# A change to a kernel

A Trainium2 kernel in raw Bass. Each change is traced through the code before it is run; then its result is given, and at the end why.

## The inputs

From the reference program:

~~~python
D_MODEL = 1024
BATCH = 1
SEQ = 256
DEPTH = 4
N_MIXERS = 3
CHUNK = 64
LN_EPS = 1e-5
RMS_EPS = 1e-6
L2_EPS = 1e-6
DN_ALPHA = (2 * DEPTH) ** 0.25
DN_BETA = (8 * DEPTH) ** -0.25
D_FF = ((8 * D_MODEL + 3 * 256 - 1) // (3 * 256)) * 256
GDN_DK = 128
GDN_DV = 128
GDN_HEADS = D_MODEL // GDN_DK
GDN_KEY = GDN_HEADS * GDN_DK
GDN_VAL = GDN_HEADS * GDN_DV
GDN_CONV = 4
GDN_QKV = 2 * GDN_KEY + GDN_VAL
GDN_IN = GDN_QKV + GDN_VAL + 2 * GDN_HEADS
HGRN_DK = 128
HGRN_HEADS = D_MODEL // HGRN_DK
HGRN_DV = D_MODEL // HGRN_HEADS
HGRN_IN = 4 * D_MODEL
GLA_HEADS = 4
GLA_KEY = D_MODEL // 2
GLA_DK = GLA_KEY // GLA_HEADS
GLA_VAL = D_MODEL
GLA_DV = GLA_VAL // GLA_HEADS
GLA_RANK = 16
GLA_TAU = 16.0
GLA_IN = 2 * GLA_KEY + 2 * GLA_VAL + GLA_RANK
N_GDN = (DEPTH + 2) // 3
N_HGRN = (DEPTH + 1) // 3
N_GLA = DEPTH // 3
F32 = jnp.float32
DEPTH_2 = 2
GROUP_WIDTH = D_MODEL // 4
HEAD_DIM = 64
N_HEADS_GROUP = GROUP_WIDTH // HEAD_DIM
D_MIX = 4 * GROUP_WIDTH
MOBA_TOPK = 3
def setup_inputs(seed=0):
    out = dict(first_inputs(seed))
    for name, value in second_inputs(seed + 1).items():
        if name != "x":
            out[name + "_2"] = value
    return out
def setup_inputs(seed=0):
    import zlib
    import numpy as np
    out = dict(_drawn_inputs(seed))
    spreads = {}
    factors = {'gdn_norm_w': 7.412,
     'hgrn_lb_logits': 8.0,
     'hgrn_norm_w': 8.0,
     'gla_b_gk': 6.282,
     'gla_norm_w': 8.0,
     'ssm_conv_b_2': 4.29,
     'ffn_conv_b_2': 3.595}
    for name, (base, spread) in spreads.items():
        noise = np.random.default_rng([zlib.crc32(name.encode()), seed]).standard_normal(out[name].shape)
        drawn = base * np.exp(spread * noise) if base else spread * noise
        out[name] = __import__('jax').numpy.asarray(drawn.astype(out[name].dtype))
    for name, factor in factors.items():
        out[name] = (out[name] * factor).astype(out[name].dtype)
    return out
~~~

## The kernel

This version passes the check below. Parts that the changes do not touch are left out, as marked.

~~~python
from contextlib import ExitStack
import numpy as np
import concourse.bass as bass
from concourse import mybir
F32 = mybir.dt.float32
F32R = mybir.dt.float32r
I32 = mybir.dt.int32
U32 = mybir.dt.uint32
ACT = mybir.ActivationFunctionType
ALU = mybir.AluOpType
AX = mybir.AxisListType
P = 128
T = 256
# ... lines 14 to 21 left out
HI = 3
# ... lines 23 to 52 left out
    def tick(self, *key):
        self._value()
        self.n += 1
        loop = self.book.loop
        if key:
            self.book.marks[(self.name,) + key] = (self.n, loop and loop.name)
        return self.sem, 1
    def name_also(self, *key):
        self.book.marks[(self.name,) + key] = (self.n, None)
    def at(self, *key, ago=0):
        n, name = self.book.marks.get((self.name,) + key, (1, None))
        if name is not None:
            stride = self.book.strides.get((name, self.name), 0)
            loop = self.book.loop
            if loop is not None and loop.name == name:
                return self.sem, (n - ago * stride) + loop.i * stride
            n += stride * (self.book.strides.get((name, "count"), 1) - 1)
        return self.sem, n
# ... lines 71 to 74 left out
        self.book, self.eng, self.name, self.count = book, eng, name, count
# ... lines 76 to 89 left out
class Psum:
# ... lines 91 to 93 left out
    def claim(self, pe, *key, bank=None):
        b = self.next % 8 if bank is None else bank
        self.next += bank is None
        if self.uses[b]:
            pe.wait_ge(*self.book.marks.get(("free", b, self.uses[b]), (self.sem, 1)))
        self.uses[b] += 1
        self.where[key] = b, self.uses[b]
        return self.banks[b]
    def bank(self, *key):
        return self.banks[self.where[key][0]]
    def release(self, signal, *key):
        self.book.marks[("free",) + self.where[key]] = signal.sem, signal.n
def units_in(kind):
    if kind == "gdn":
        u = [(4096, 16, "pair8", "ba", 0)]
        u += [(256 * i, 256, "cm", "conv", 2 * i) for i in range(12)]
        u += [(3072 + 256 * i, 256, "cm", "gate", 2 * i) for i in range(4)]
    elif kind == "hgrn":
        u = [(1024 + 256 * i, 256, "cm", "f", 2 * i) for i in range(4)]
        u += [(256 * i, 256, "cm", "qsilu", 2 * i) for i in range(4)]
        u += [(2048 + 256 * i, 256, "tok", "v", i) for i in range(4)]
        u += [(3072 + 256 * i, 256, "cm", "gate", 2 * i) for i in range(4)]
    elif kind == "gla":
        u = [(3072, 16, "row16", "gk", 0)]
        u += [(256 * i, 256, "cm", "qscaled", 2 * i) for i in range(2)]
        u += [(512 + 256 * i, 256, "cm", "k", 2 * i) for i in range(2)]
        u += [(1024 + 256 * i, 256, "tok", "v", i) for i in range(4)]
        u += [(2048 + 256 * i, 256, "cm", "gate", 2 * i) for i in range(4)]
    else:
        mla, sb, ssm = 768, 1120, 1888
        u = [(ssm + 768, 4, "row4", "dt", 0)]
        u += [(ssm + 256 + 256 * i, 256, "cm", "xbc", 2 * i) for i in range(2)]
        u += [(0, 256, "cm", "plain", 0), (256, 256, "cm", "plain", 2), (512, 256, "tok", "vmoba", 0)]
        u += [(mla, 192, "cq", "cq", 0), (mla + 192, 160, "ckv", "ckv", 0)]
        u += [(sb, 256, "cm", "plain", 10), (sb + 256, 256, "cm", "plain", 12), (sb + 512, 256, "tok", "vsb", 0)]
        u += [(ssm, 256, "cm", "z", 0)]
    return u
# ... lines 131 to 136 left out
def build(nc, A, out, book, layers=len(CHAIN), debug=None):
    book.restart()
    with ExitStack() as ctx:
# ... lines 140 to 148 left out
        def signal(name):
# ... lines 150 to 154 left out
        pj = sb("pj", [P, 32, T])
# ... lines 156 to 162 left out
        rows = sb("rows", [16, 6, T])
# ... lines 164 to 185 left out
        def flat(ap):
            return ap[:, :, :].rearrange("p a b -> p (a b)") if len(ap.shape) == 3 else ap
        lt = mats[:, 0:8, :]
        at = mats[:, 8:16, :]
# ... lines 190 to 196 left out
        decayed_sum = flat(inv[:, 16:32, :])
# ... lines 198 to 208 left out
        wgk2 = flat(dec)[0:16, 0:512]
# ... lines 210 to 213 left out
        def pj2(i):
            return flat(pj[:, i:i + 2, :])
# ... lines 216 to 230 left out
        def level_diff(lv, heads):
            return flat(ct if lv % 2 == 0 else sq)[:, 0:heads * T].rearrange("p (n c) -> p n c", c=2 << lv)
# ... lines 233 to 239 left out
        gk_loaded = sem("gk_loaded")
        pool_setup, dve_setup, act_setup, pe_setup = map(signal, ("pool_setup", "dve_setup", "act_setup", "pe_setup"))
        pe_unit = signal("pe_unit")
# ... lines 243 to 249 stand in the diff
        pe_filler = signal("pe_filler")
        pe_out, act_out = map(signal, ("pe_out", "act_out"))
        psum = Psum(book, banks, out_stored)
        sizes = []
        for kind, _ in CHAIN[:layers]:
            sizes += [KT * w for _, w, *_ in units_in(kind)] + [SLOT] * (4 + 3 * F_STEPS)
# ... lines 256 to 267 left out
        for row, name in ((R_MIXG, "mix_ln_g"), (R_MIXB, "mix_ln_b"), (R_FFNG, "ffn_ln_g"), (R_FFNB, "ffn_ln_b")):
            param_rows(PT_LN, row, tiles_of(A[name]))
        for l in range(2):
            param_rows(PT_CONV + l, 0, tiles_of(A["gdn_conv_w"][l]))
        for row, name in ((R_RMSMIX, "mix_norm_g_2"), (R_RMSFFN, "ffn_norm_g_2"), (R_LB, "hgrn_lb_logits"),
                          (R_GDN, "gdn_norm_w"), (R_HGRN, "hgrn_norm_w"), (R_GLA, "gla_norm_w"), (R_BGK, "gla_b_gk"),
                          (R_CONVB, "ssm_conv_b_2"), (R_SSMG, "ssm_norm_g_2"), (R_KVG, "mla_kv_norm_g_2")):
            param_rows(PT_MISC, row, tiles_of(A[name]))
        param_rows(PT_MISC, R_QG0, A["mla_q_norm_g_2"][:, 0:P])
        param_rows(PT_MISC, R_QG1, A["mla_q_norm_g_2"][:, P:P + 64], 64)
        for half in range(2):
            param_rows(PT_MISC, R_MOBAG, A["moba_qk_g_2"].rearrange("l a c -> (l a) c"), 64, 64 * half)
            d = A["ssm_d_2"].rearrange("l (a b) -> (l a) b", b=2)[:, half:half + 1].rearrange("r (b c) -> r b c", b=1)
            PARAM_LOADS.append((stage[R_SSMD:R_SSMD + 4, PT_MISC * P + 64 * half:PT_MISC * P + 64 * half + 64]
                                .rearrange("r (b c) -> r b c", c=1), d.to_broadcast([4, 64, 1])))
        param_rows(PT_MISC, R_MLAG, A["mla_qk_g_2"].rearrange("l a c -> (l a) c"), 96)
        param_rows(PT_MISC, R_HEADG, A["head_out_g_2"].rearrange("l m (a b) c -> (l m a) (b c)", b=2))
        for l in range(2):
            param_rows(PT_SSM, 16 * l, tiles_of(A["ssm_conv_w_2"][l]))
        taps = A["ffn_conv_w_2"].rearrange("l j (t c) -> (l j t) c", c=P)
# ... lines 288 to 299 left out
        def _(pe):
# ... lines 301 to 332 left out
            def project(layer, kind, parts_ready):
                nonlocal unit
                for n, (c0, w, how, name, idx) in enumerate(units_in(kind)):
# ... lines 336 to 341 left out
                            "cq": [(left, 0, P, ALL), (b[0:64, T:2 * T], P, 64, ALL)],
                            "ckv": [(left, 0, P, ALL), (b[0:96, T:2 * T], 64, 96, ALL)],
                            "tok": [(left, 0, T, slice(0, HALF)), (right, 0, T, slice(HALF, T))]}[how]
# ... lines 345 to 350 stand in the diff
                    b = psum.claim(pe, "out", layer, n)
                    products(unit, [(b[:, 0:T], 0, P, ALL), (b[:, T:2 * T], P, P, ALL)], KT, T, (xh, xl),
                             **(mixed(layer) if n == 0 else {}))\
                        .then_inc(*pe_unit.tick("out", layer, n))
                    unit += 1
            def mixed(layer):
                act_sig, dve_sig = {"gdn": (act_gdn, dve_gdn), "four": (act_four, dve_four)}\
                    .get(CHAIN[layer][0], (act_gla, dve_gla))
# ... lines 359 to 442 left out
            def gdn(layer):
                for g in range(8):
                    b = psum.claim(pe, "qk2", layer, g)
                    pe.wait_ge(*act_gdn.at("square", layer, g))
                    nc.tensor.matmul(b[:, :], ones[:, :], gsq(g), start=True, stop=True).then_inc(*pe_gdn.tick("qk2", layer, g))
                b = psum.claim(pe, "tok", layer)
                pe.wait_ge(*dve_gdn.at("rows", layer))
# ... lines 450 to 452 left out
                m.then_inc(*pe_gdn.tick("tok", layer))
                for g in range(4):
                    b = psum.claim(pe, "v", layer, g)
                    pe.wait_ge(*act_proj.at("conv", layer, 11))
# ... lines 457 to 460 left out
                    m.then_inc(*pe_gdn.tick("v", layer, g))
                for h in range(8):
# ... lines 463 to 465 left out
                    m.then_inc(*pe_gdn.tick("bcast", layer, h))
# ... lines 467 to 471 left out
                for lv in range(1, 7):
                    for g in range(4):
# ... lines 474 to 479 left out
                        m.then_inc(*pe_gdn.tick("cx", layer, lv, g))
# ... lines 481 to 488 left out
                for g in range(2):
# ... lines 490 to 494 left out
                    m.then_inc(*pe_gdn.tick("u0", layer, g))
                for g in range(2):
# ... lines 497 to 501 left out
                    m.then_inc(*pe_gdn.tick("lu", layer, g))
                for g in range(2):
# ... lines 504 to 509 left out
                    m.then_inc(*pe_gdn.tick("u1", layer, g))
                for g in range(4):
# ... lines 512 to 515 left out
                    m.then_inc(*pe_gdn.tick("o", layer, g))
                    if g:
                        head_norm(layer, g - 1, act_gdn, pe_gdn, False)
                head_norm(layer, 3, act_gdn, pe_gdn, False)
            def gdn_scores(layer, h):
                pe.wait_ge(*dve_gdn.at("kbeta", layer, h))
                b = psum.claim(pe, "kk", layer, h)
                causal(b, pj[:, 8 + h, :], sq[:, h, :]).then_inc(*pe_gdn.tick("kk", layer, h))
                b = psum.claim(pe, "qk", layer, h)
                causal(b, pj[:, 8 + h, :], pj[:, h, :]).then_inc(*pe_gdn.tick("qk", layer, h))
            def gdn_transpose(layer, lv, g):
# ... lines 527 to 530 left out
                m.then_inc(*pe_gdn.tick("transposed", layer, lv, g))
            def gdn_correct(layer, lv, g):
# ... lines 533 to 542 left out
                m.then_inc(*pe_gdn.tick("z", layer, lv, g))
            def head_norm(layer, g, act_sig, pe_sig, both):
                b = psum.claim(pe, "o2", layer, g)
                pe.wait_ge(*act_sig.at("o2", layer, g))
                if both:
                    nc.tensor.matmul(b[:, 0:T], ones[:, :], sq[:, 2 * g, :], start=True, stop=False)
                    m = nc.tensor.matmul(b[:, 0:T], ones[:, :], sq[:, 2 * g + 1, :], start=False, stop=True)
# ... lines 550 to 568 stand in the diff
                    if lv >= 0 and FILL[kind + " level"]:
                        stay_awake(FILL[kind + " level"])
                    if lv >= 0:
                        pe.wait_ge(*dve_gla.at("decayed", layer, lv))
                    src = at_level(lv)
                    for g in range(heads // 2):
# ... lines 575 to 579 left out
                        m.then_inc(*pe_gla.tick("level", layer, lv, g))
                pe.wait_ge(*dve_gla.at("decayed", layer, 7))
                src = at_level(7)
                for g in range(heads // 4):
# ... lines 584 to 588 left out
                    m.then_inc(*pe_gla.tick("cross", layer, g))
                for g in range(4):
                    b = psum.claim(pe, "o", layer, g)
                    pe.wait_ge(*dve_gla.at("causal", layer))
                    for j in (2 * g, 2 * g + 1):
                        m = values(b[:, (j % 2) * T:(j % 2 + 1) * T], vb[:, 0, j * P:(j + 1) * P],
                                   vb[:, 1, j * P:(j + 1) * P], at[:, j if kind == "hgrn" else j // 2, :])
                    m.then_inc(*pe_gla.tick("o", layer, g))
                    if g:
                        head_norm(layer, g - 1, act_gla, pe_gla, kind == "gla")
                head_norm(layer, 3, act_gla, pe_gla, kind == "gla")
            def four(layer):
# ... lines 601 to 634 left out
                pe.wait_ge(*dve_four.at("rows", layer))
# ... lines 636 to 640 left out
                pe.wait_ge(*act_proj.at("xbc", layer, 1))
# ... lines 642 to 645 left out
                for g in range(2):
# ... lines 647 to 653 left out
                    causal(b, pj[r, 20, :], pj[r, 21, :]).then_inc(*pe_four.tick("bc", layer, g))
# ... lines 655 to 663 left out
                for h in range(4):
                    b = psum.claim(pe, "z", layer, h)
                    r = slice(64 * (h % 2), 64 * (h % 2) + 64)
                    causal(b, pj[r, 12 + h // 2, :], pj[r, 10 + h // 2, :]).then_inc(*pe_four.tick("z", layer, h))
# ... lines 668 to 730 left out
            for layer, (kind, _) in enumerate(CHAIN[:layers]):
# ... lines 732 to 745 left out
                else:
# ... lines 747 to 751 left out
                    gdn(layer) if kind == "gdn" else gla(layer, kind)
# ... lines 753 to 773 left out
        def _(sp):
            unit = 0
            def load(dst, src, i=None):
                nonlocal unit
                if unit >= RING:
                    sp.wait_ge(*of_unit(pe_unit, unit - RING, i))
                sp.dma_start(dst, src).then_inc(w_loaded[unit % RING], 16)
# ... lines 781 to 784 left out
            for dst, src in IN_LOADS:
                sp.dma_start(dst, src, allow_slow_non_contiguous=True).then_inc(in_loaded, 16)
            sp.wait_ge(*pool_setup.at("stage"))
            for dst, src in PARAM_LOADS:
                sp.dma_start(dst, src, allow_slow_non_contiguous=True).then_inc(param_loaded, 16)
            for layer, (kind, l) in enumerate(CHAIN[:layers]):
                w_in, w_out = {"gdn": ("gdn_w_in", "gdn_w_out"), "hgrn": ("hgrn_w_in", "hgrn_w_out"),
                               "gla": ("gla_w_in", "gla_w_out"), "four": ("w_in_2", "w_out_2")}[kind]
                for n, (c0, width, *_) in enumerate(units_in(kind)):
                    load(*columns(A[w_in], l, c0, width))
                if kind == "four":
                    sp.wait_ge(*(pe_gdn.at("o", layer - 1, 3) if layer == DEPTH else pe_four.at("o", layer - 1, 2)))
                    for dst, src in ((mlaw[:, 0:384], A["mla_w_uq_2"][l, 0:P, :]), (mlaw[0:64, 384:768], A["mla_w_uq_2"][l, P:P + 64, :]),
                                     (mlaw[:, 768:1280], A["mla_w_ukv_2"][l, :, :])):
                        sp.dma_start(dst, src).then_inc(mla_loaded, 16)
                if kind == "gla":
                    sp.wait_ge(*pe_gdn.at("o", 0, 3))
                    sp.dma_start(wgk2, A["gla_w_gk2"][l, :, :]).then_inc(gk_loaded, 16)
                for n in range(4):
                    load(*columns(A[w_out], l, 256 * n, 256))
                f_in, f_out, fl = (A["ffn_w_in"], A["ffn_w_down"], layer) if layer < DEPTH else \
                    (A["ffn_w_in_2"], A["ffn_w_out_2"], l)
                F = F_TILES * P
                w_up = f_in[fl, :, :].rearrange("(k p) n -> p k n", p=P)
# ... lines 809 to 824 left out
                with Loop(book, sp, f"ffn{layer}", F_PAIRS) as i:
# ... lines 826 to 829 left out
            for g in range(4):
                sp.wait_ge(*act_out.at("final", g))
                k = 2 * g
                for t in range(2):
                    sp.dma_start(out[0, t * HALF:(t + 1) * HALF, k * P:(k + 2) * P], yt[:, t, k * P:(k + 2) * P]).then_inc(out_stored, 16)
            sp.wait_ge(out_stored, 16 * 8)
        @block.gpsimd
        def _(pool):
# ... lines 838 to 883 left out
            def split(count, i=None):
                nonlocal unit
                for _ in range(min(count, len(sizes) - unit)):
                    part = slice(sizes[unit] * DVE_SHARE // 8, sizes[unit])
                    pool.wait_ge(*of_unit(dve_hi, unit, i))
                    g.tensor_tensor(w_lo[:, unit % RING, part], ring[:, unit % RING, part], w_hi[:, unit % HI, part], ALU.subtract).then_inc(*pool_lo.tick())
                    unit += 1
            def rest(layer, count):
                nonlocal unit
                split(4 + 2 + RING)
                u0 = unit
                with Loop(book, pool, f"ffn{layer}", F_PAIRS) as i:
# ... lines 896 to 904 stand in the diff
                for h in range(8):
                    pool.wait_ge(*act_gdn.at("decay", layer, h))
                    d = dec[:, h % 2, :]
                    g.tensor_tensor(d, d, incl[:, :], ALU.mult).then_inc(*pool_gdn.tick("decay", layer, h))
                for lv in range(7):
                    for q in range(4):
                        t, h0 = q // 2, 4 * (q % 2)
                        pool.wait_ge(*(dve_gdn.at("lt", layer, h0 + 3) if lv == 0 else
                                       dve_gdn.at("XT", layer, 0, q) if lv == 1 else pe_gdn.at("cx", layer, lv - 1, q)))
                        g.tensor_tensor(ct[:, 4 * q:4 * q + 4, :], lt[:, h0:h0 + 4, t * T:t * T + HALF],
                                        level[:, lv:lv + 1, :].to_broadcast([P, 4, HALF]), ALU.mult)\
                            .then_inc(*pool_gdn.tick("masked", layer, lv, q))
                rest(layer, HI)
        @block.scalar
        def _(act):
# ... lines 920 to 950 left out
            def project(layer, kind, l):
                for n, (c0, w, how, name, idx) in enumerate(units_in(kind)):
# ... lines 953 to 955 left out
                    if name in ("conv", "xbc"):
                        act.wait_ge(*dve_conv.at("conv", layer, idx // 2))
                        if name == "conv":
                            run(s, pj2(idx), pj2(idx), ACT.Silu, "conv", layer, idx // 2)
                        else:
                            for c in (idx, idx + 1):
                                run(s, pj[:, 18 + c, :], pj[:, 18 + c, :], ACT.Silu, "xbc", layer, idx // 2,
                                    bias=par(PT_MISC * P + R_CONVB + l * 4 + c))
                        continue
                    act.wait_ge(*pe_unit.at("unit", layer, n))
                    if name == "ba":
                        run(s, rows[0:8, 2:4, :].rearrange("p a n -> p (a n)"), b[0:8, :], ACT.Copy, "ba", layer)
                    elif name == "gate":
                        run(s, pj2(24 + idx), b[:, :], ACT.Silu, "gate", layer, idx)
                    elif name == "f":
                        run(s, pj2(8 + idx), b[:, :], ACT.Copy, "f", layer, idx)
                    elif name == "qsilu":
                        run(s, pj2(idx), b[:, :], ACT.Silu, "q", layer, idx)
                    elif name in ("v", "vmoba", "vsb"):
                        c = {"v": T * idx, "vmoba": 0, "vsb": 2 * T}[name]
                        run(s, vb[:, :, c:c + T], b[:, :].rearrange("p (t n) -> p t n", t=2), ACT.Copy, name, layer, idx)
                    elif name == "gk":
                        run(s, rows[0:16, 4, :], b[0:16, 0:T], ACT.Copy, "gk", layer)
                    elif name == "qscaled":
                        run(s, pj2(idx), b[:, :], ACT.Copy, "q", layer, idx, scale=128.0 ** -0.5)
                    elif name == "k":
                        run(s, pj2(4 + idx), b[:, :], ACT.Copy, "k", layer, idx)
                    elif name == "dt":
                        run(s, rows[0:4, 2, :], b[0:4, 0:T], ACT.Copy, "dt", layer)
                    elif name == "plain":
                        run(s, pj2(idx), b[:, :], ACT.Copy, "plain", layer, idx)
                    elif name == "cq":
                        run(s, pj[:, 6, :], b[:, 0:T], ACT.Copy)
                        run(s, pj[0:64, 7, :], b[0:64, T:2 * T], ACT.Copy, "cq", layer)
                    elif name == "ckv":
                        run(s, pj[:, 8, :], b[:, 0:T], ACT.Copy)
                        run(s, yb_t[64:96, 4:8, :], b[64:96, T:2 * T].rearrange("p (a n) -> p a n", a=1).to_broadcast([32, 4, T]),
                            ACT.Copy, "ckv", layer)
# ... lines 994 to 999 stand in the diff
                act.wait_ge(*pe_norm.at("square", n))
                rstd(act_norm, stat[:, 0, 0:T], psum.bank("square", n)[:, 0:T], ("square", n), 1.0, eps, "rstd", n)
            def high_parts(n, biases=None):
# ... lines 1003 to 1055 left out
            def gdn(layer, l):
# ... lines 1057 to 1060 left out
                log1p_exp(s, rows[0:8, 4:6, :].rearrange("p a n -> p (a n)"), rows[0:8, 2:4, :].rearrange("p a n -> p (a n)"),
# ... lines 1062 to 1064 left out
                run(s, rows[0:8, 1, :], rows[0:8, 1, :], ACT.Exp, "beta", layer)
                for g in range(8):
                    act.wait_ge(*pe_gdn.at("qk2", layer, g))
                    if g >= 4:
                        act.wait_ge(*dve_gdn.at("unit", layer, g - 4))
                    rstd(s, stat[:, g % 4, :], psum.bank("qk2", layer, g)[:, :], ("qk2", layer, g), 1.0, C_RMS_EPS,
                         "rstd", layer, "qk", g, bias=const[:, C_QSCALE:C_QSCALE + 1] if g < 4 else None)
                for h in range(8):
                    act.wait_ge(*dve_gdn.at("difference", layer, h))
                    d = dec[:, h % 2, :]
                    run(s, d, d, ACT.Exp, "decay", layer, h)
                def transposed(lv, g):
                    act.wait_ge(*pe_gdn.at("transposed", layer, lv, g))
# ... lines 1078 to 1082 left out
                for lv in range(1, 7):
                    for g in range(4):
                        act.wait_ge(*pe_gdn.at("cx", layer, lv, g))
# ... lines 1086 to 1092 left out
                        transposed(lv, 3)
                for what, t in (("u0", 0), ("u1", 1)):
                    for g in range(2):
                        act.wait_ge(*pe_gdn.at(what, layer, g))
# ... lines 1097 to 1103 stand in the diff
                if kind == "hgrn":
                    act.wait_ge(*dve_gla.at("logits", layer))
                    run(s, flat(lbs[:, 0:4]), flat(lbs[:, 0:4]), ACT.Exp, "exp logits", layer)
                    act.wait_ge(*dve_gla.at("bounds", layer))
                    run(s, flat(lbs[:, 4:6]), flat(lbs[:, 4:6]), ACT.Ln, "log bounds", layer)
                else:
                    for g in range(2):
                        act.wait_ge(*pe_gla.at("gk", layer, g))
                        b = psum.bank("gk", layer, g)
                        for j in range(2):
                            c = 2 * g + j
                            run(s, pj[:, 8 + c, :], b[:, j * T:(j + 1) * T], ACT.Identity, "gk", layer, g,
                                bias=par(PT_MISC * P + R_BGK + c))
                        psum.release(s, "gk", layer, g)
                f = flat(pj[:, 8:8 + heads, :])
                act.wait_ge(*(act_proj.at("f", layer, 6) if kind == "hgrn" else s.now()))
                run(s, flat(ct)[:, 0:n], f, ACT.Abs)
                act.wait_ge(*s.now())
                run(s, flat(ct)[:, 0:n], flat(ct)[:, 0:n], ACT.Exp, scale=-1.0)
                act.wait_ge(*s.now())
                run(s, flat(sq)[:, 0:n], flat(ct)[:, 0:n], ACT.Ln, "log1p f", layer, bias=1.0)
                if kind == "hgrn":
                    act.wait_ge(*dve_gla.at("log k", layer))
                    for h in range(8):
                        run(s, yb_t[:, h, :], ct_t[:, h, :], ACT.Exp, "k", layer, bias=lbs[:, 5, h:h + 1])
                    act.wait_ge(*dve_gla.at("f against bound", layer))
                    run(s, flat(sq), flat(sq), ACT.Abs)
                    act.wait_ge(*s.now())
                    run(s, flat(sq), flat(sq), ACT.Exp, scale=-1.0)
                    act.wait_ge(*s.now())
# ... lines 1134 to 1141 stand in the diff
                head_norms(layer, s, pe_gla, dve_gla, kind == "gla", 1.0 / (128 if kind == "hgrn" else 256))
            def four(layer, l):
                s = act_four
                run(s, flat(sq[:, 0:3, :])[:, 0:T], pj[:, 6, :], ACT.Square)
                run(s, sq[0:64, 1, :], pj[0:64, 7, :], ACT.Square)
                run(s, sq[:, 2, :], pj[:, 8, :], ACT.Square, "csq", layer)
# ... lines 1148 to 1150 left out
                log1p_exp(s, rows[0:4, 3, :], rows[0:4, 2, :], "log1p dt", layer)
# ... lines 1152 to 1182 left out
                for h in range(4):
                    act.wait_ge(*dve_four.at("difference", layer, h))
# ... lines 1185 to 1251 left out
        def _(dve):
            v = nc.vector
            def tt(sig, out_, a, b, op, *key):
                v.tensor_tensor(out_, a, b, op).then_inc(*sig.tick(*key))
            def ts(sig, out_, a, s1, op0, s2=None, op1=None, *key):
                if op1 is None:
                    v.tensor_scalar(out_, a, s1, None, op0).then_inc(*sig.tick(*key))
                else:
                    v.tensor_scalar(out_, a, s1, s2, op0, op1).then_inc(*sig.tick(*key))
            def stt(sig, out_, a, s1, b, op0, op1, *key):
                v.scalar_tensor_tensor(out=out_, in0=a, scalar=s1, in1=b, op0=op0, op1=op1).then_inc(*sig.tick(*key))
            def scan(sig, out_, in_, *key):
                n = in_.shape[0]
                v.tensor_tensor_scan(out_, const[0:n, C_ONE:C_ONE + 1].to_broadcast([n, T]), in_, 0.0, ALU.mult, ALU.add)\
                    .then_inc(*sig.tick(*key))
# ... lines 1267 to 1279 left out
            def split(count=1, i=None):
                nonlocal unit
                for _ in range(min(count, len(sizes) - unit)):
                    n, share = sizes[unit], sizes[unit] * DVE_SHARE // 8
                    w, high = ring[:, unit % RING, :], w_hi[:, unit % HI, :]
                    dve.wait_ge(*loaded(unit, i))
                    if unit >= HI:
                        dve.wait_ge(*of_unit(pe_unit, unit - HI, i))
                    v.tensor_copy(high[:, 0:n], w[:, 0:n]).then_inc(*dve_hi.tick())
                    dve.wait_ge(*of_unit(dve_hi, unit, i))
                    v.tensor_tensor(w_lo[:, unit % RING, 0:share], w[:, 0:share], high[:, 0:share], ALU.subtract).then_inc(*dve_lo.tick())
                    unit += 1
            def hidden_parts(par_, *key):
# ... lines 1293 to 1296 left out
                tt(dve_ffn, low, src, high, ALU.subtract, "hidden lo", *key)
            def setup():
# ... lines 1299 to 1303 left out
                ts(s, trig[:, 3, :], trig[:, 0, :], freqs[:, 1:2], ALU.mult)
                ts(s, trig[:, 1, :], trig[:, 0, :], freqs[:, 0:1], ALU.mult)
                turn = sq[:, 0:4, :]
                for j in (1, 3):
                    dve.wait_ge(*s.now())
                    ts(s, turn[:, j, :], trig[:, j, :], float(1 / (2 * np.pi)), ALU.mult)
                    dve.wait_ge(*s.now())
                    ts(s, turn[:, j, :], turn[:, j, :], 12582912.0, ALU.add)
                    dve.wait_ge(*s.now())
                    ts(s, turn[:, j, :], turn[:, j, :], 12582912.0, ALU.subtract)
# ... lines 1314 to 1317 left out
                    ts(s, trig[:, j - 1, :], trig[:, j, :], float(np.pi / 2), ALU.add)
                    dve.wait_ge(*s.now())
                    ts(s, turn[:, j, :], trig[:, j - 1, :], float(np.pi), ALU.is_gt, float(-2 * np.pi), ALU.mult)
                    dve.wait_ge(*s.now())
                    tt(s, trig[:, j - 1, :], trig[:, j - 1, :], turn[:, j, :], ALU.add)
                dve.wait_ge(*s.now())
# ... lines 1324 to 1329 stand in the diff
                        continue
                    base, tiles, n_tiles = (0, (PT_CONV + l) * P, 24) if name == "conv" else \
                        (18, PT_SSM * P + l * 16, 4)
                    dve.wait_ge(*pe_unit.at("unit", layer, n))
                    b = psum.bank("proj", layer, n)
                    conv(dve_conv, [pj[:, base + idx + j, :] for j in range(2)], [b[:, j * T:(j + 1) * T] for j in range(2)],
                         lambda j, tap: par(tiles + tap * n_tiles + idx + j), 4, ("conv", layer, idx // 2))
                    psum.release(dve_conv, "proj", layer, n)
            def residual(n, key, scale):
                for m in range(4):
                    if key[0] == "out":
                        split()
# ... lines 1342 to 1349 left out
            def layer_norm(n, g_col, b_col, is_input=True):
                s = dve_norm
                dve.wait_ge(*pe_norm.at("mean", n))
                mean = psum.bank("mean", n)[:, 0:T].rearrange("p (a n) -> p a n", a=1).to_broadcast([P, 2, T])
                for m in range(4):
                    tt(s, xn[:, 2 * m:2 * m + 2, :], x[:, 2 * m:2 * m + 2, :], mean, ALU.subtract, "centred", n, m)
# ... lines 1356 to 1359 left out
                for k in range(KT):
                    dve.wait_ge(*s.at("scaled", n, k))
                    ts(s, x[:, k, :], xn[:, k, :], par(b_col + k), ALU.add, None, None, "normed", n, k)
# ... lines 1363 to 1419 left out
            def head_norms(layer, sig, act_sig, pe_sig, both, w_col, w_step):
                dve.wait_ge(*act_proj.at("gate", layer, 6))
# ... lines 1422 to 1439 left out
            def gdn(layer, l):
                s = dve_gdn
                dve.wait_ge(*act_proj.at("ba", layer))
# ... lines 1443 to 1453 left out
                v.tensor_copy(rows[0:8, 5, :], rows[0:8, 1, :]).then_inc(*s.tick("rows", layer))
                for g in range(8):
                    dve.wait_ge(*act_gdn.at("rstd", layer, "qk", g))
                    tt(s, pj2(2 * g), pj2(2 * g), stat[:, g % 4, :], ALU.mult, "unit", layer, g)
                dve.wait_ge(*pe_gdn.at("tok", layer))
# ... lines 1459 to 1462 left out
                for g in range(4):
                    t, h0 = g // 2, 4 * (g % 2)
                    dve.wait_ge(*pe_gdn.at("v", layer, g))
# ... lines 1466 to 1470 left out
                def scores(h):
                    dve.wait_ge(*pool_gdn.at("decay", layer, h))
                    dve.wait_ge(*pe_gdn.at("kk", layer, h))
                    tt(s, lt[:, h, :], psum.bank("kk", layer, h)[:, 0:TRI], dec[:, h % 2, :], ALU.mult, "lt", layer, h)
                    psum.release(s, "kk", layer, h)
                    dve.wait_ge(*pe_gdn.at("qk", layer, h))
                    tt(s, at[:, h, :], psum.bank("qk", layer, h)[:, 0:TRI], dec[:, h % 2, :], ALU.mult)
                    psum.release(s, "qk", layer, h)
                for h in range(8):
                    dve.wait_ge(*pe_gdn.at("bcast", layer, h))
                    dve.wait_ge(*s.now())
                    b = psum.bank("bcast", layer, h)
                    ts(s, dec[:, h % 2, 0:T], b[:, 0:T], cols[:, 0, h:h + 1], ALU.subtract, 0.0, ALU.min)
                    ts(s, dec[:, h % 2, T:TRI], b[:, HALF:T], cols[:, 2, h:h + 1], ALU.subtract, 0.0, ALU.min,
                       "difference", layer, h)
                    tt(s, sq[:, h, :], pj[:, 8 + h, :], b[:, T:2 * T], ALU.mult, "kbeta", layer, h)
# ... lines 1487 to 1490 left out
                for g in range(4):
                    dve.wait_ge(*pool_gdn.at("masked", layer, 0, g))
                    tt(s, inv[:, 16 + 4 * g:16 + 4 * g + 4, :], ident[:, :].rearrange("p (a n) -> p a n", a=1).to_broadcast([P, 4, P]),
                       ct[:, 4 * g:4 * g + 4, :], ALU.subtract, "XT", layer, 0, g)
                for lv in range(1, 7):
                    for g in range(4):
                        dve.wait_ge(*pe_gdn.at("z", layer, lv, g))
                        b = psum.bank("z", layer, lv, g)[:, 0:4 * HALF2].rearrange("p (h n) -> p h n", h=4)
                        if lv < 6:
                            X = first_halves(inv[:, 4 * g:4 * g + 4, :], lv)
                            tt(s, X, X, b.rearrange("p h (n c) -> p h n c", c=1 << lv), ALU.subtract, "X", layer, lv, g)
                        else:
                            XT = inv[0:HALF2, 16 + 4 * g:16 + 4 * g + 4, HALF2:HALF]
                            tt(s, XT, XT, b[0:HALF2], ALU.subtract, "XT", layer, lv, g)
                        psum.release(s, "z", layer, lv, g)
                for g in range(2):
                    dve.wait_ge(*pe_gdn.at("lu", layer, g))
                    r = vb[:, 1, 512 * g:512 * (g + 1)]
                    tt(s, r, r, psum.bank("lu", layer, g)[:, :], ALU.subtract, "rhs", layer, g)
                    psum.release(s, "lu", layer, g)
                head_norms(layer, s, act_gdn, pe_gdn, False, PT_MISC * P + R_GDN + l, 0)
            def gla(layer, kind, l):
                s = dve_gla
                heads = 8 if kind == "hgrn" else 4
                n = heads * T
# ... lines 1516 to 1521 stand in the diff
                    tt(s, m, lg[:, 0, :], lg[:, 1, :], ALU.max)
                    for d in (2, 3):
                        dve.wait_ge(*s.now())
                        tt(s, m, m, lg[:, d, :], ALU.max)
                    dve.wait_ge(*s.now())
                    tt(s, lbs[:, 0:4, :], lg, lbs[:, 6:7, :].to_broadcast([P, 4, KT]), ALU.subtract, "logits", layer)
                    dve.wait_ge(*act_gla.at("exp logits", layer))
# ... lines 1529 to 1535 left out
                    tt(s, lbs[:, 0:2, :], lbs[:, 0:2, :], lbs[:, 6:7, :].to_broadcast([P, 2, KT]), ALU.mult)
                    dve.wait_ge(*s.now())
                    tt(s, lbs[:, 4, :], lbs[:, 0, :], lbs[:, 1, :], ALU.add)
                    dve.wait_ge(*s.now())
                    tt(s, lbs[:, 4, :], lbs[:, 4, :], lbs[:, 0, :], ALU.subtract)
                    dve.wait_ge(*s.now())
# ... lines 1542 to 1564 stand in the diff
                else:
# ... lines 1566 to 1579 stand in the diff
                        dve.wait_ge(*(pe_gla.at("level", layer, lv - 2, heads // 2 - 1)))
                    dve.wait_ge(*act_gla.at("decay", layer, lv))
                    d = level_diff(lv, heads)
                    o = flat(at_level(lv)[:, 0:heads, :]).rearrange("p (n c) -> p n c", c=c)
                    k3 = flat(kk[:, 0:heads, :]).rearrange("p (n c) -> p n c", c=c)
                    q3 = flat(q).rearrange("p (n c) -> p n c", c=c)
                    tt(s, o[:, :, 0:h], k3[:, :, 0:h], d[:, :, 0:h], ALU.mult)
                    tt(s, o[:, :, h:c], q3[:, :, h:c], d[:, :, h:c], ALU.mult, "decayed", layer, lv)
                def masked(lv):
                    m = ident[:, :] if lv < 0 else level[:, lv, :]
                    m = m.bitcast(U32).rearrange("p (a b n) -> p a b n", a=1, b=1).to_broadcast([P, 2, 2, P])
                    a4 = at[:, :, :].rearrange("p h (a n) -> p h a n", a=3)
                    for g in range(heads // 2):
                        dve.wait_ge(*pe_gla.at("level", layer, lv, g))
                        v.copy_predicated(a4[:, 2 * g:2 * g + 2, 0:3:2, :], m,
# ... lines 1595 to 1604 stand in the diff
                    if lv == 0:
                        v.memset(flat(at), 0.0).then_inc(*s.tick("zero", layer))
                    dve.wait_ge(*s.now())
                    masked(lv - 1)
                for g in range(heads // 4):
                    dve.wait_ge(*pe_gla.at("cross", layer, g))
# ... lines 1611 to 1614 left out
                head_norms(layer, s, act_gla, pe_gla, kind == "gla", PT_MISC * P + (R_HGRN if kind == "hgrn" else R_GLA),
                           kind == "gla")
            def four(layer, l):
                s = dve_four
                dve.wait_ge(*act_proj.at("dt", layer))
                ts(s, rows[0:4, 2, :], rows[0:4, 2, :], hssm[0:4, 2 + l:3 + l], ALU.add, None, None, "dt + bias", layer)
                dve.wait_ge(*act_four.at("log1p dt", layer))
                stt(s, rows[0:4, 1, :], rows[0:4, 2, :], 0.0, rows[0:4, 3, :], ALU.max, ALU.add)
                dve.wait_ge(*act_four.at("a", layer))
                dve.wait_ge(*s.now())
                ts(s, rows[0:4, 2, :], rows[0:4, 1, :], head[0:4, 6:7], ALU.mult, -1.0, ALU.mult)
                dve.wait_ge(*s.now())
                scan(s, rows[0:4, 0, :], rows[0:4, 2, :], "rows", layer)
                dve.wait_ge(*act_four.at("c rstd", layer, 0))
                stt(s, pj[:, 6, :], pj[:, 6, :], par(PT_MISC * P + R_QG0 + l), stat[:, 3, 0:T], ALU.mult, ALU.mult)
                stt(s, pj[0:64, 7, :], pj[0:64, 7, :], params[0:64, PT_MISC * P + R_QG1 + l:PT_MISC * P + R_QG1 + l + 1],
                    stat[0:64, 3, 0:T], ALU.mult, ALU.mult)
                dve.wait_ge(*act_four.at("c rstd", layer, 1))
                stt(s, pj[:, 8, :], pj[:, 8, :], par(PT_MISC * P + R_KVG + l), stat[:, 3, T:2 * T], ALU.mult, ALU.mult,
# ... lines 1634 to 1730 left out
                dve.wait_ge(*act_proj.at("z", layer))
# ... lines 1732 to 1792 left out
def write(nc, arrays, book, layers=len(CHAIN)):
    A = {n: nc.dram_tensor(f"in_{n}_dram", a.shape, mybir.dt.from_np(a.dtype), kind="ExternalInput").ap()
# ... lines 1795 to 1808 left out
~~~

## The check

Each version is built for the chip and then run in the instruction-level simulator with its race detector on. The run must end, and the outputs must be finite and agree with the reference within bounds. A version can fail by a data race, a semaphore race, a deadlock, NaN or inf, wrong values, a read of memory that it has not written, or a refusal by the build. The simulator fills memory that was never written with NaN and refuses most reads of bytes that still belong to an earlier tile.

## Change 1, to the kernel above

~~~diff
--- before.py
+++ after.py
@@ -243,7 +243,7 @@
         dve_hi, dve_lo, pool_lo = map(signal, ("dve_hi", "dve_lo", "pool_lo"))
         act_proj, dve_conv = map(signal, ("act_proj", "dve_conv"))
         pe_gdn, act_gdn, dve_gdn, pool_gdn = map(signal, ("pe_gdn", "act_gdn", "dve_gdn", "pool_gdn"))
-        pe_gla, act_gla, dve_gla = map(signal, ("pe_gla", "act_gla", "dve_gla"))
+        pe_gla, act_gla, dve_gla, pool_gla = map(signal, ("pe_gla", "act_gla", "dve_gla", "pool_gla"))
         pe_four, act_four, dve_four = map(signal, ("pe_four", "act_four", "dve_four"))
         pe_norm, act_norm, dve_norm = map(signal, ("pe_norm", "act_norm", "dve_norm"))
         act_ffn, dve_ffn = map(signal, ("act_ffn", "dve_ffn"))
@@ -345,6 +345,8 @@
                     products(unit, outs, KT, w, (xh, xl), **(parts_ready if n == 0 else {}))\
                         .then_inc(*pe_unit.tick("unit", layer, n))
                     unit += 1
+                    if kind == "gla" and n == 2:
+                        gla_gates(layer)
             def out_project(layer):
                 nonlocal unit
                 for n in range(4):
@@ -550,19 +552,19 @@
                 else:
                     m = nc.tensor.matmul(b[:, :], ones[:, :], two(sq, g), start=True, stop=True)
                 m.then_inc(*pe_sig.tick("o2", layer, g))
+            def gla_gates(layer):
+                pe.wait_ge(*act_proj.at("gk", layer))
+                pe.wait_ge(gk_loaded, 16)
+                for g in range(2):
+                    b = psum.claim(pe, "gk", layer, g)
+                    for j in range(2):
+                        m = nc.tensor.matmul(b[:, j * T:(j + 1) * T], wgk2[:, (2 * g + j) * P:(2 * g + j + 1) * P],
+                                             rows[0:16, 4, :], start=True, stop=True)
+                    m.then_inc(*pe_gla.tick("gk", layer, g))
             def gla(layer, kind):
                 heads = 8 if kind == "hgrn" else 4
                 q = pj[:, 0:heads, :]
                 k = yb_t[:, 0:8, :] if kind == "hgrn" else pj[:, 4:8, :]
-                if kind == "gla":
-                    pe.wait_ge(*act_proj.at("gk", layer))
-                    pe.wait_ge(gk_loaded, 16)
-                    for g in range(2):
-                        b = psum.claim(pe, "gk", layer, g)
-                        for j in range(2):
-                            m = nc.tensor.matmul(b[:, j * T:(j + 1) * T], wgk2[:, (2 * g + j) * P:(2 * g + j + 1) * P],
-                                                 rows[0:16, 4, :], start=True, stop=True)
-                        m.then_inc(*pe_gla.tick("gk", layer, g))
                 pe.wait_ge(*dve_gla.at("qk", layer))
                 pe.wait_ge(*act_gla.at("k", layer))
                 for lv in range(-1, 7):
@@ -896,9 +898,21 @@
                     split(RING, i)
                 unit = u0 + RING * F_PAIRS
                 split(RING + 1 + count)
+            def differences(layer, heads):
+                pool.wait_ge(*dve_gla.at("cumulated", layer))
+                pool.wait_ge(*act_gla.at("k", layer))
+                for lv in range(8):
+                    if lv >= 2:
+                        pool.wait_ge(*dve_gla.at("decayed", layer, lv - 2))
+                    g3 = flat(pj[:, 8:8 + heads, :]).rearrange("p (n c) -> p n c", c=2 << lv)
+                    g.tensor_tensor(level_diff(lv, heads), g3,
+                                    g3[:, :, (1 << lv) - 1:1 << lv].to_broadcast([P, heads * T // (2 << lv), 2 << lv]),
+                                    ALU.subtract).then_inc(*pool_gla.tick("difference", layer, lv))
             split(HI)
             for layer, (kind, _) in enumerate(CHAIN[:layers]):
                 split(len(units_in(kind)) - HI)
+                if kind in ("hgrn", "gla"):
+                    differences(layer, 8 if kind == "hgrn" else 4)
                 if kind != "gdn":
                     rest(layer, HI)
                     continue
@@ -994,6 +1008,8 @@
                     elif name == "z":
                         run(s, pj2(16), b[:, :], ACT.Silu, "z", layer)
                     psum.release(s, *key)
+                    if kind in ("hgrn", "gla") and (name, idx) in (("f", 6), ("k", 2)):
+                        gla_decays(layer, kind)
                 act.wait_ge(*act_proj.now())
                 log_exp_tables()
             def norm_rstd(n, eps):
@@ -1097,7 +1113,7 @@
                         run(s, four_tiles(ct, 2 * t + g), psum.bank(what, layer, g)[:, :], ACT.Copy, what, layer, g)
                         psum.release(s, what, layer, g)
                 head_norms(layer, s, pe_gdn, dve_gdn, False, 1.0 / 128)
-            def gla(layer, kind, l):
+            def gla_decays(layer, kind):
                 s = act_gla
                 heads = 8 if kind == "hgrn" else 4
                 n = heads * T
@@ -1134,8 +1150,11 @@
                     run(s, flat(ct), flat(sq), ACT.Ln, "log1p f2", layer, bias=1.0)
                 else:
                     run(s, const[:, 6:7], const[:, 0:1], ACT.Copy, "k", layer)
+            def gla(layer, kind, l):
+                s = act_gla
+                heads = 8 if kind == "hgrn" else 4
                 for lv in range(8):
-                    act.wait_ge(*dve_gla.at("difference", layer, lv))
+                    act.wait_ge(*pool_gla.at("difference", layer, lv))
                     d = level_diff(lv, heads)
                     run(s, d[:, :, 0:1 << lv], d[:, :, 0:1 << lv], ACT.Exp, scale=-1.0)
                     run(s, d[:, :, 1 << lv:], d[:, :, 1 << lv:], ACT.Exp, "decay", layer, lv)
@@ -1324,6 +1343,8 @@
                 ts(s, flat(trig), flat(trig), 3.1415925, ALU.min, -3.1415925, ALU.max, "angles")
             def project(layer, kind, l):
                 for n, (c0, w, how, name, idx) in enumerate(units_in(kind)):
+                    if kind in ("hgrn", "gla"):
+                        continue
                     if n + HI < len(units_in(kind)):
                         split()
                     if name not in ("conv", "xbc"):
@@ -1516,6 +1537,10 @@
                 f = flat(pj[:, 8:8 + heads, :])
                 q = pj[:, 0:heads, :]
                 kk = yb_t if kind == "hgrn" else pj[:, 4:8, :]
+                end = unit + len(units_in(kind)) - HI
+                def due(count=1):
+                    split(min(count, end - unit))
+                due(3 if kind == "hgrn" else 4)
                 if kind == "hgrn":
                     lg = params[:, PT_MISC * P + R_LB:PT_MISC * P + R_LB + 32].rearrange("p (d k) -> p d k", d=4)
                     m = lbs[:, 6, :]
@@ -1542,23 +1567,26 @@
                     ts(s, lbs[:, 5, :], lbs[:, 4, :], -1.0, ALU.mult, 1.0, ALU.add)
                     dve.wait_ge(*s.now())
                     ts(s, flat(lbs[:, 4:6]), flat(lbs[:, 4:6]), 1e-19, ALU.max, None, None, "bounds", layer)
+                    due()
                     dve.wait_ge(*act_proj.at("f", layer, 6))
                 else:
                     dve.wait_ge(*act_gla.at("gk", layer, 1))
+                due()
                 dve.wait_ge(*act_gla.at("log1p f", layer))
                 stt(s, decayed_sum[:, 0:n], f, 0.0, flat(sq)[:, 0:n], ALU.min, ALU.subtract)
                 dve.wait_ge(*s.now())
                 if kind == "hgrn":
                     tt(s, flat(ct), decayed_sum, f, ALU.subtract, "log k", layer)
+                    due()
                     dve.wait_ge(*act_gla.at("log bounds", layer))
                     for h in range(8):
                         ts(s, sq[:, h, :], decayed_sum[:, h * T:(h + 1) * T], lbs[:, 5, h:h + 1], ALU.add, lbs[:, 4, h:h + 1], ALU.subtract,
                            "f against bound", layer)
+                    due()
                     dve.wait_ge(*s.now())
                     for h in range(8):
                         ts(s, decayed_sum[:, h * T:(h + 1) * T], decayed_sum[:, h * T:(h + 1) * T], lbs[:, 5, h:h + 1], ALU.add, lbs[:, 4, h:h + 1], ALU.max)
-                    dve.wait_ge(*act_proj.at("q", layer, 6))
-                    ts(s, flat(q), flat(q), 128.0 ** -0.5, ALU.mult)
+                    due(2)
                     dve.wait_ge(*act_gla.at("log1p f2", layer))
                     dve.wait_ge(*s.now())
                     tt(s, decayed_sum, decayed_sum, flat(ct), ALU.add)
@@ -1566,14 +1594,17 @@
                     ts(s, decayed_sum[:, 0:n], decayed_sum[:, 0:n], 1.0 / 16, ALU.mult)
                 dve.wait_ge(*s.now())
                 for h in range(heads):
-                    scan(s, pj[:, 8 + h, :], decayed_sum[:, h * T:(h + 1) * T], "qk", layer)
+                    scan(s, pj[:, 8 + h, :], decayed_sum[:, h * T:(h + 1) * T], "cumulated", layer)
+                    if h == 3:
+                        due()
+                due(2)
+                dve.wait_ge(*act_proj.at("q", layer, 6 if kind == "hgrn" else 2))
+                if kind == "hgrn":
+                    ts(s, flat(q), flat(q), 128.0 ** -0.5, ALU.mult)
+                s.name_also("qk", layer)
+                due(len(units_in(kind)))
                 dve.wait_ge(*s.now())
                 dve.wait_ge(*act_gla.at("k", layer))
-                def difference(lv):
-                    g3 = flat(pj[:, 8:8 + heads, :]).rearrange("p (n c) -> p n c", c=2 << lv)
-                    tt(s, level_diff(lv, heads), g3,
-                       g3[:, :, (1 << lv) - 1:1 << lv].to_broadcast([P, n // (2 << lv), 2 << lv]), ALU.subtract,
-                       "difference", layer, lv)
                 def decayed(lv):
                     h, c = 1 << lv, 2 << lv
                     if lv >= 2:
@@ -1595,10 +1626,7 @@
                                           psum.bank("level", layer, lv, g)[:, :].rearrange("p (h a n) -> p h a n", h=2, a=2))\
                             .then_inc(*s.tick("masked", layer, lv))
                         psum.release(s, "level", layer, lv, g)
-                difference(0)
                 for lv in range(8):
-                    if lv < 7:
-                        difference(lv + 1)
                     if lv == 0:
                         dve.wait_ge(*pe_unit.at("unit", layer, len(units_in(kind)) - 1))
                     decayed(lv)
~~~

### Trace

1. The hunks, in order.
- Signals: a new `pool_gla`, one more semaphore, incremented by the Pool engine.
- PE `project`: after unit n == 2 of the "gla" kind it calls `gla_gates(layer)`.
- PE `gla_gates`: the block that waits for `act_proj "gk"` and `gk_loaded`, claims two PSUM banks and multiplies `wgk2` by `rows[0:16, 4, :]` moves out of `gla`.
- Pool: `differences(layer, heads)` writes `level_diff` (`ct` or `sq`) from `pj[:, 8:]`, after the layer's splits.
- ACT `project`: `gla_decays` is called after ("f", 6) or ("k", 2). `gla` keeps the level exponentials, which now wait on `pool_gla`.
- DVE `project`: hgrn and gla do nothing there. Their splits are spread through `gla` by `due`.
- DVE `gla`: the scans are named "cumulated", the scaling of q moves later, `name_also("qk", ...)` is added, and `difference` goes.

2. `pool_gla`. Only `differences` ticks it, eight times per hgrn or gla layer: `.then_inc(*pool_gla.tick("difference", layer, lv))`. ACT waits under the same key, `pool_gla.at("difference", layer, lv)`. There is a single incrementing engine and no clear is printed. Closed.

3. Pool operands. `g.tensor_tensor` reads `pj` and writes `ct` or `sq`, which are indexed as SBUF tensors and are not PSUM banks, so the Trainium skill's ban on GpSimd with PSUM is not met. The input `g3` holds heads·T elements. Its broadcast has heads·T/(2<<lv) groups, each repeated 2<<lv times: 1024 groups of 2 for hgrn at lv 0, and 8 groups of 256 at lv 7. The shapes agree. Pool waits on "cumulated", whose mark is the last scan's tick, so all eight (or four) scans have counted.

4. Is the reuse of `ct` and `sq` by Pool ordered? Level lv uses the buffer of lv-2. Pool waits for `dve_gla.at("decayed", layer, lv - 2)`, the DVE reader of that buffer, and that DVE instruction waited for ACT's "decay". For lv 0 and 1, Pool waits on `act_gla.at("k", layer)`. In hgrn this follows the "log k" input in `ct`. The later "log1p f2" use of `ct` and `sq` is covered by "cumulated", because DVE waits for "log1p f2" before the add that feeds the scans. Closed.

5. Does the hgrn interleaving have a cycle? There are 16 units, three of them split beforehand. `end` is 3 + 13 = 16.
- `due(3)` splits 3, 4 and 5, needing PE units 0 to 2.
- The next split, 6, comes after "bounds", and that chain needs ACT to reach ("f", 6), which is unit 3. Unit 3 is already split.
- Splits 7 to 14 need PE units 4 to 11. While ACT sits in `gla_decays` it releases none of units 4 to 11, and those fill eight banks. Unit 12 claims the bank of unit 4.
- Split 15, in the last `due`, is the first that needs PE unit 12. By then DVE has supplied everything ACT waits for in `gla_decays`, so ACT returns to units 4 onward and releases the banks.
Pool's 13 splits wait only on `dve_hi`, and DVE makes all of them before its first `decayed`. No cycle closes in this layer.

6. In gla, "qk" is only a second name for the last scan, since no scaling of q follows. Could PE read q or k before ACT's copies land? PE's claims in the layer would be unit 0, q0, q1, gk0, gk1, k0, k1, four v and four gate: fifteen. Claim 14 (counted from 0) waits for the release of claim 6, which is k1, on `act_proj`. That semaphore is a count by ACT alone, so the value covers q0, q1, k0 and k1 as well. The level matmuls come after that claim. Closed by the `pe.wait_ge` in `claim`.

7. The moved gate block needs `wgk2` in SBUF: `pe.wait_ge(gk_loaded, 16)`. Who increments `gk_loaded`? The one printed increment is on SP: `sp.dma_start(wgk2, A["gla_w_gk2"][l, :, :]).then_inc(gk_loaded, 16)`. No hunk touches SP. Its program order for this layer is first `for n, (c0, width, *_) in enumerate(units_in(kind)): load(...)` over all 13 units, and then `if kind == "gla":` with the wgk2 load. Does SP reach that load while PE is stopped after unit 2?

8. `load` contains `if unit >= RING: sp.wait_ge(*of_unit(pe_unit, unit - RING, i))`. The gla layer follows other layers, so every load there waits. With n local to the layer, the load of unit n needs PE unit n - RING finished. The last, n = 12, needs PE unit 12 - RING. PE has ticked units 0 to 2 and then stands in `gla_gates`. SP passes only if 12 - RING ≤ 2, so only if RING is at least 10.

9. The definition of RING is in the lines left out, but the printed counts constrain it. D_FF = (8959 // 768)·256 = 11·256 = 2816, or 22 tiles of 128. Pool's `rest` consumes (4 + 2 + RING) + RING·F_PAIRS + (RING + 1 + HI) units. Pool starts it with the mixer's units complete and must end HI = 3 units into the next layer. `sizes` gives 4 + 3·F_STEPS per layer for this part. So RING·(F_PAIRS + 2) + 3 = 3·F_STEPS. With steps of 256 columns F_STEPS is 11, so RING·(F_PAIRS + 2) = 30. A pair of steps has 2·3 = 6 units, and the loop body is `split(RING, i)`, so RING = 6 and F_PAIRS = 3. The equation holds exactly.

10. Could RING be 10 or more on space grounds? A slot of KT·256 fp32 values is 8·256·4 = 8192 bytes per partition. `ring` and `w_lo` have RING slots each and `w_hi` has three. With 10 and four-byte elements, and if the three share no bytes, that is 23·8 = 184 KiB, and `pj` adds 32·256·4 = 32 KiB. That sum of 216 KiB would exceed the roughly 208 KiB that the Trainium skill's SBUF page gives as usable on trn2. Neither the width of `w_lo` nor where it and `w_hi` lie is printed, so this can at most support step 9, not replace it.

11. With RING = 6, run the queues. PE finishes gla units 0, 1 and 2. SP then loads units 6, 7 and 8. For unit 9 SP waits for PE unit 3. PE, before unit 3, waits at `pe.wait_ge(gk_loaded, 16)`. The DMA that raises `gk_loaded` stands behind the loads of units 9 to 12 in SP's program. Neither wait can be met. In the code before the change PE reached this wait after all 13 units, so SP's last load needed only PE unit 6, which had ticked.

12. Can another engine break it? `pe_unit` is ticked only by PE, and the load of `wgk2` has no second issuer. The other wait before it, `pe_gdn.at("o", 0, 3)`, belongs to layer 0 and is long met. DVE's `due(4)` also stops at unit 6, whose split needs PE unit 3, and ACT stops waiting for later units. No engine advances.

13. Remaining places. `gla_decays` writes `ct`, `sq`, `yb_t` and `decayed_sum` while PE may still read `xh` and `xl` for later units. Where those two live is in lines left out, so nothing is concluded. That would be a possible race in the hgrn layer, earlier than the gla layer, but no printed line shows such an alias.

14. Weighing: the cycle between SP's ring load of unit 9 and PE's wait on `gk_loaded` is certain on every schedule once RING is 6, and the unit counts lead to 6. The hgrn layer traces clean in the printed lines. The forecast is a hang in the gla layer.

Verdict before the run: it deadlocks (chance of passing: 6 in 100).

### Result

The version deadlocked.

~~~text
DeadlockException: Deadlock detected!
simulate(): machine quiescent with 26 timeline(s) still parked — deadlock:
  core 0 I-16178: parked on SemWait { wait: SyncWait { sync_type: semaphore, id: 115, ant_name: Some("pe_unit"), wait_mode: sem_ge_imm, wait_value: Some(111), wait_reg: None }, receive_overhead_ns: 0 }
  core 0 I-17155: parked on SemWait { wait: SyncWait { sync_type: semaphore, id: 116, ant_name: Some("dve_hi"), wait_mode: sem_ge_imm, wait_value: Some(114), wait_reg: None }, receive_overhead_ns: 35 }
  core 0 I-18194: parked on SemWait { wait: SyncWait { sync_type: semaphore, id: 115, ant_name: Some("pe_unit"), wait_mode: sem_ge_imm, wait_value: Some(111), wait_reg: None }, receive_overhead_ns: 8 }
[cut]
~~~

## Trying a fix

Step 11 found this. The layers before gla tick `pe_unit` 54 + 53 = 107 times, so 111 is gla unit 3, which SP and DVE await; `dve_hi` 114 is Pool waiting for unit 6. The message is cut before any `gk_loaded` line. The gate weights must leave SP before unit 9.

~~~diff
--- before.py
+++ after.py
@@ -795,4 +795,7 @@
                 for n, (c0, width, *_) in enumerate(units_in(kind)):
                     load(*columns(A[w_in], l, c0, width))
+                    if kind == "gla" and n == 6:
+                        sp.wait_ge(*pe_gdn.at("o", 0, 3))
+                        sp.dma_start(wgk2, A["gla_w_gk2"][l, :, :]).then_inc(gk_loaded, 16)
                 if kind == "four":
                     sp.wait_ge(*(pe_gdn.at("o", layer - 1, 3) if layer == DEPTH else pe_four.at("o", layer - 1, 2)))
@@ -800,7 +803,4 @@
                                      (mlaw[:, 768:1280], A["mla_w_ukv_2"][l, :, :])):
                         sp.dma_start(dst, src).then_inc(mla_loaded, 16)
-                if kind == "gla":
-                    sp.wait_ge(*pe_gdn.at("o", 0, 3))
-                    sp.dma_start(wgk2, A["gla_w_gk2"][l, :, :]).then_inc(gk_loaded, 16)
                 for n in range(4):
                     load(*columns(A[w_out], l, 256 * n, 256))
~~~

SP's load of unit 6 needs only PE unit 0, so the weights are sent while PE can still stand after unit 2. Starting after PE unit 0 also keeps the write to `dec` behind the hgrn layer. DVE's remaining splits and the fifteen PSUM claims trace without a cycle. Counts and space are unchanged. What remains is a race in the gla layer, hidden until now, through an alias in left-out lines. Chance of passing: 86 in 100.

The patched version passed the check.

The pass confirms that the cycle is gone and that no second fault shows in the simulator; the patched version was not run on a chip. The patch cures the fault and keeps all of change 1. The totals 54 and 53 and the unit 6 bound rest on left-out F_STEPS and RING; that hgrn uses `dec` is a guess.

## Why change 1 failed

A wait is met only if its increment can be issued without anything the waiting engine has still to do. The rule comes from the code's program order on SP and PE and from the message. Before change 1 the order was protected by PE's place: it waited for `gk_loaded` after all 13 units. A chip would hang as well (not run): the Trainium skill's hang page names unsatisfiable semaphore waits as a cause.

The trace in hindsight. The forecast was right. Step 11 decided it, on steps 7 to 9. Step 13 is false in "`gla_decays` writes `ct`, `sq`, `yb_t` and `decayed_sum`": the printed ACT code never writes `decayed_sum`; DVE does. Steps 9 and 10 rested on left-out lines: RING = 6 came from the unit equation and an assumed F_STEPS of 11, and 10 on an assumed width of `w_lo` and on `ring`, `w_lo` and `w_hi` sharing no bytes. The message's numbers support the unit totals. Step 13's open doubt about `xh` and `xl` is settled for the simulator: the patched version, which changes only SP's order, passed.

To carry over. When a wait moves earlier on a consumer engine, check that the issuing engine reaches the instruction that meets it without first needing, directly or through other engines, anything the now-stopped consumer has still to do, such as freeing a ring slot.
